# Macaron transformer block with two feed-forwards, dilated attention and depthwise convolution

A Trainium2 kernel in Tile, and a series of changes to it. Each change is traced through the code, then its result is given.

The kernel runs 1280 tokens in ten blocks of 128 through a gated feed-forward, a mixing layer of attention and convolution, and a second feed-forward. Weights and activations are split into `hi` and `lo` F32R parts, and TensorE accumulates their products in PSUM: four one-bank slots in `psg` and two two-bank slots in `psd`. RMS norms and residuals are cut into stages that `step` interleaves with the matmuls, on ScalarE, VectorE and GpSimd, with `x` and `tmp` having two slots each in SBUF. Attention runs scores, transposes, value products and `combine` at fixed lags over 72 (head, group) pairs. Data dependencies and slot releases between tiles order the engines, and `tc.manual_schedule()` keeps each engine's instructions in the order in which the code writes them.

## The inputs

The reference program's inputs, by name, type and shape:

~~~text
x_prompt: float32 [1, 256, 1024]
x_sample: float32 [1, 1024, 1024]
ffn1_pre_g: float32 [1, 1024]
ffn1_w_gu: float32 [1, 1024, 5632]
ffn1_w_down: float32 [1, 2816, 1024]
ffn1_post_g: float32 [1, 1024]
mix_pre_g: float32 [1, 1024]
w_in: float32 [1, 1024, 2560]
conv_w: float32 [1, 31, 1, 512]
conv_b: float32 [1, 512]
conv_ln_g: float32 [1, 512]
conv_ln_b: float32 [1, 512]
w_out: float32 [1, 1024, 1024]
mix_post_g: float32 [1, 1024]
ffn2_pre_g: float32 [1, 1024]
ffn2_w_gu: float32 [1, 1024, 5632]
ffn2_w_down: float32 [1, 2816, 1024]
ffn2_post_g: float32 [1, 1024]
final_g: float32 [1, 1024]
~~~

## The kernel

This version passes the check below.

~~~python
from contextlib import ExitStack
import numpy as np
import concourse.bass as bass
import concourse.tile as tile
from concourse import mybir
from concourse.masks import make_identity
from concourse._compat import with_exitstack
F32 = mybir.dt.float32
F32R = mybir.dt.float32r
AF = mybir.ActivationFunctionType
OP = mybir.AluOpType
PSUM = bass.MemoryType.PSUM
DRAM = bass.MemoryType.DRAM
P = 128
D = 1024
KT = D // P
FF = 2816
NF = FF // P
NS = 1024
NPR = 256
NT = NS + NPR
NB = NT // P
TILES = ((0, 4), (4, 4), (8, 2))
AW = 512
NH = 8
HD = 64
CK = 31
PAD = CK // 2
NEG = -1e30
def tables():
    p = np.arange(P)
    c, j = p // 32, p % 32
    n = np.arange(256)
    ks, kc, kj = n // 128, n // 32 % 4, n % 32
    ki = 32 * ks + kj - 16
    da = np.abs((4 * j + c)[:, None] - (4 * ki + kc)[None])
    near = (da <= 64) * 1
    x = np.arange(384)
    dr = np.abs(x[None] - 128 - p[:, None])
    de = 4 * dr
    def tab(d, mult, slope):
        with np.errstate(divide="ignore"):
            t = np.log(mult.astype(np.float64)) - slope * d
        return np.where(mult > 0, t, NEG).astype(np.float32)
    out = np.zeros((NH, 2, P, 768), np.float32)
    for h in range(NH):
        s = 2.0 ** (-8.0 * (h + 1) / NH)
        for i, ok in enumerate((ki > -99, ki >= 0, ki < 32)):
            out[h, 1, :, 256 * i:256 * i + 256] = tab(da, near * ok[None], s)
        out[h, 0, :, 0:384] = tab(de, (dr <= 64) * 1 + (dr % 4 == 0) * 1, s)
        out[h, 0, :, 384:768] = tab(dr, (dr <= 64) * 1 + (dr % 4 == 0) * 1 + (dr % 16 == 0) * 1, s)
    return out
class Stream:
    def __init__(self, t, units):
        self.t, self.units = t, units
        self.raw, self.w, self.nl, self.nc = {}, {}, 0, 0
    def load_to(self, n):
        while self.nl < min(n, len(self.units)):
            src, shape, _ = self.units[self.nl]
            raw = self.t.wp.tile([P, D], F32, name="raw", tag="raw", bufs=2)
            v = raw if len(shape) == 1 else raw.rearrange("p (a b) -> p a b", a=shape[0])
            self.t.nc.sync.dma_start(v, src)
            self.raw[self.nl] = raw
            self.nl += 1
    def conv_to(self, n):
        nc = self.t.nc
        while self.nc < min(n, len(self.units)):
            i = self.nc
            self.load_to(i + 1)
            raw = self.raw.pop(i)
            pool, tag = self.units[i][2] or (self.t.wp, "w")
            hi = pool.tile([P, D], F32R, name="whi", tag=tag)
            lo = pool.tile([P, D], F32R, name="wlo", tag=tag)
            nc.scalar.activation(hi, raw, AF.Copy)
            nc.vector.tensor_tensor(lo, raw, hi.bitcast(F32), op=OP.subtract)
            self.w[i] = hi, lo
            self.nc += 1
            self.load_to(i + 3)
class Trunk:
    def __init__(self, tc, ctx, a):
        self.tc, self.nc, self.ctx, self.a = tc, tc.nc, ctx, a
        nc = self.nc
        self.const = ctx.enter_context(tc.tile_pool(name="const", bufs=1))
        self.ident = self.const.tile([P, P], F32, name="ident")
        make_identity(nc, self.ident)
        self.mhalf = self.const.tile([P, 1], F32, name="mhalf")
        nc.gpsimd.memset(self.mhalf, -0.5)
        self.zero = self.const.tile([P, 1], F32, name="zero")
        nc.gpsimd.memset(self.zero, 0.0)
        self.hp = ctx.enter_context(tc.tile_pool(name="hp", bufs=1))
        self.stp = ctx.enter_context(tc.tile_pool(name="stp", bufs=4))
        self.tp = ctx.enter_context(tc.tile_pool(name="tp", bufs=2))
        self.psg = ctx.enter_context(tc.tile_pool(name="psg", bufs=4, space=PSUM))
        self.psd = ctx.enter_context(tc.tile_pool(name="psd", bufs=2, space=PSUM))
        self.dp = ctx.enter_context(tc.tile_pool(name="dp", bufs=1, space=DRAM))
        self.hT = {}
        self.stages, self.live, self.ready, self.stale = (), [], [], set()
        self.bg = []
        self.mmn = 0
    def tmp(self, tag, shape=(P, D), dt=F32):
        return self.tp.tile(list(shape), dt, name=tag, tag=tag)
    def bank(self, name):
        return self.psg.tile([P, 512], F32, name=name, tag="g")
    def two_banks(self, name):
        return self.psd.tile([P, D], F32, name=name, tag="d")
    def background(self, us):
        while self.bg and us > 0:
            f, cost, _ = self.bg.pop(0)
            f()
            us -= cost
    def rows(self, prompt, sample, b):
        if b < 8:
            c, h = divmod(b, 2)
            return sample.rearrange("(i c) d -> c i d", c=4)[c, h * P:(h + 1) * P, :]
        return prompt[(b - 8) * P:(b - 7) * P, :]
    def new_hT(self, t):
        n = TILES[t][1] * P
        self.hT[t] = [self.hp.tile([P, KT, n], F32R, name=f"hT{t}{s}", tag=f"h{t}{s}") for s in "hl"]
    def mm3(self, out, lh, rh, first, last):
        mm = self.nc.tensor.matmul
        mm(out, lh[0], rh[0], start=first, stop=False)
        mm(out, lh[0], rh[1], start=False, stop=False)
        mm(out, lh[1], rh[0], start=False, stop=last)
    def rstd(self, src, junk, mul):
        nc = self.nc
        st = self.stp.tile([P, 2], F32, name="st", tag="st", bufs=8)
        nc.scalar.activation(junk, src, AF.Square, accum_out=st[:, 0:1])
        nc.gpsimd.tensor_scalar(st[:, 0:1], st[:, 0:1], 1.0 / (D * mul * mul), 1e-6 / (mul * mul),
                                op0=OP.mult, op1=OP.add)
        nc.gpsimd.tensor_tensor(st[:, 1:2], st[:, 0:1], self.mhalf, op=OP.pow)
        return st[:, 1:2]
    def scaled(self, out, x, r, g):
        self.nc.vector.scalar_tensor_tensor(out, x, r, g, op0=OP.mult, op1=OP.mult)
    def to_hT(self, b, src):
        nc = self.nc
        t = min(b // 4, 2)
        if b == TILES[t][0]:
            self.new_hT(t)
        o = (b - TILES[t][0]) * P
        for i in range(2):
            ps = self.bank("psT").rearrange("p (k m) -> p k m", k=4)
            for k in range(4):
                nc.tensor.transpose(ps[:, k], src[:, (4 * i + k) * P:(4 * i + k + 1) * P], self.ident)
            hi, lo = (z[:, 4 * i:4 * i + 4, o:o + P] for z in self.hT[t])
            nc.scalar.activation(hi, ps, AF.Copy)
            nc.vector.tensor_tensor(lo, ps, hi.bitcast(F32), op=OP.subtract)
    def gain(self, name):
        g = self.tmp("g")
        self.nc.sync.dma_start(g, self.a[name].to_broadcast([P, D]))
        return g
    def chain(self, src, xrows, mul, gpost, gnext, spill=None, out=None):
        nc = self.nc
        V = {}
        def s1(b):
            x = self.tmp("x")
            nc.sync.dma_start(x, xrows(b))
            V[b] = [x, self.tmp("tmp")]
            V[b].append(self.rstd(src(b), V[b][1], mul))
        def s2(b):
            x, tmp, r = V[b]
            self.scaled(tmp, src(b), r, gpost)
            nc.vector.tensor_tensor(x, x, tmp, op=OP.add)
            if spill is not None:
                nc.gpsimd.dma_start(spill[b * P:(b + 1) * P, :], x)
            V[b].append(self.rstd(x, tmp, 1.0))
        def s3(b):
            x, _, _, r = V[b]
            h = self.tmp("tmp")
            self.scaled(h, x, r, gnext)
            V[b] = h
            if out is not None:
                nc.sync.dma_start(out(b), h)
        def s4(b):
            if out is None:
                self.to_hT(b, V[b])
            V.pop(b)
        return s1, s2, s3, s4
    def step(self):
        for i in range(len(self.live)):
            b, k = self.live[i]
            self.stages[k](b)
            self.live[i] = (b, k + 1)
        self.live = [(b, k) for b, k in self.live if k < len(self.stages)]
        if self.ready:
            b = self.ready.pop(0)
            self.stages[0](b)
            if len(self.stages) > 1:
                self.live.append((b, 1))
    def ensure(self, t):
        b1 = sum(TILES[t])
        while any(b < b1 for b, _ in self.live) or any(b < b1 for b in self.ready):
            self.step()
    def finish(self):
        while self.live or self.ready:
            self.step()
    def first(self, gname):
        nc = self.nc
        g = self.gain(gname)
        V = {}
        def s1(b):
            x = self.tmp("x")
            nc.sync.dma_start(x, self.rows(self.a["x_prompt"], self.a["x_sample"], b))
            V[b] = x, self.tmp("tmp")
            V[b] += (self.rstd(x, V[b][1], 1.0),)
        def s2(b):
            x, tmp, r = V[b]
            self.scaled(tmp, x, r, g)
            self.to_hT(b, tmp)
        return s1, s2
    def ffn_units(self, w_gu, w_down):
        wgu = w_gu.rearrange("(k p) f -> p k f", p=P)
        units = []
        for f in range(NF):
            units.append((wgu[:, :, f * P:(f + 1) * P], (KT, P), None))
            units.append((wgu[:, :, FF + f * P:FF + (f + 1) * P], (KT, P), None))
            units.append((w_down[f * P:(f + 1) * P, :], (D,), None))
        return units
    def ffn(self, pool, S, base, y, done):
        nc = self.nc
        act, pend = {}, []
        def lo_now():
            while pend:
                pend.pop(0)()
        def gu(f, t):
            n = TILES[t][1] * P
            if f == 0:
                self.ensure(t)
            hh, hl = self.hT[t]
            ps = []
            for s in range(2):
                o = self.bank("psgu")
                wh, wl = (z.rearrange("p (k m) -> p k m", k=KT) for z in S.w[base + 3 * f + s])
                for k in range(KT):
                    self.mm3(o[:, :n], (wh[:, k], wl[:, k]), (hh[:, k, :n], hl[:, k, :n]), k == 0, k == KT - 1)
                ps.append(o)
                if s == 0 or t < 2:
                    self.step()
            S.conv_to(base + 3 * f + 4 + t)
            tag = "c" if t == 2 else ""
            s = pool.tile([P, 512], F32, name="sg", tag="sg", bufs=1)
            ah = pool.tile([P, n], F32R, name="ah", tag="ah" + tag, bufs=1 if tag else 2)
            al = pool.tile([P, n], F32R, name="al", tag="al" + tag, bufs=1 if tag else 2)
            nc.scalar.activation(s[:, :n], ps[0][:, :n], AF.Silu)
            nc.vector.tensor_tensor(s[:, :n], s[:, :n], ps[1][:, :n], op=OP.mult)
            nc.scalar.activation(ah, s[:, :n], AF.Copy)
            pend.append(lambda: nc.vector.tensor_tensor(al, s[:, :n], ah.bitcast(F32), op=OP.subtract))
            act[f, t] = ah, al
        def dn(f, t):
            dh, dl = S.w[base + 3 * f + 2]
            ah, al = act.pop((f, t))
            b0, nb = TILES[t]
            for j in range(nb):
                o = self.two_banks("psd")
                bl = slice(j * P, (j + 1) * P)
                for h in range(2):
                    c = slice(h * 512, (h + 1) * 512)
                    self.mm3(o[:, c], (ah[:, bl], al[:, bl]), (dh[:, c], dl[:, c]), True, True)
                yb = y[b0 + j]
                if f == 0:
                    nc.scalar.activation(yb, o, AF.Copy)
                else:
                    nc.vector.tensor_tensor(yb, yb, o, op=OP.add)
                lo_now()
        L = NF - 1
        for f in range(L):
            gu(f, 0)
            if f:
                dn(f - 1, 2)
            else:
                lo_now()
            gu(f, 1)
            dn(f, 0)
            gu(f, 2)
            dn(f, 1)
        gu(L, 0)
        dn(L - 1, 2)
        lo_now()
        dn(L, 0)
        done(0)
        gu(L, 1)
        lo_now()
        gu(L, 2)
        dn(L, 1)
        done(1)
        lo_now()
        dn(L, 2)
        done(2)
    def w_in_units(self):
        w = self.a["w_in"].rearrange("(k p) f -> p k f", p=P)
        col = lambda c: (w[:, :, c:c + P], (KT, P), None)
        ab = lambda j: [col(3 * AW + j * P), col(4 * AW + j * P)]
        qk = lambda j: [col(j * P), col(AW + j * P)]
        vs = [(w[:, 2 * i:2 * i + 2, 2 * AW:3 * AW], (2, AW), None) for i in range(4)]
        return ab(0) + ab(1) + vs + ab(2) + qk(0) + ab(3) + qk(1) + qk(2) + qk(3)
    def w_in(self, pool, conv_pool, S, base, qd, qb, kd, vd, cv):
        nc = self.nc
        NG = NT + 4 * PAD
        NC = NG - 2 * PAD
        glu, cacc, cpool = {}, {}, []
        def mm_cols(o, u, t):
            n = TILES[t][1] * P
            hh, hl = self.hT[t]
            wh, wl = (z.rearrange("p (k m) -> p k m", k=KT) for z in S.w[base + u])
            for k in range(KT):
                self.mm3(o[:, :n], (wh[:, k], wl[:, k]), (hh[:, k, :n], hl[:, k, :n]), k == 0, k == KT - 1)
            return o[:, :n]
        U_AB, U_V, U_QK = (0, 2, 8, 12), 4, (10, 14, 16, 18)
        def glu_tile(j, t):
            n = TILES[t][1] * P
            self.ensure(t)
            while t == 0 and any(c == j - 2 for _, _, c in self.bg):
                self.background(0.1)
            if t == 0:
                glu[j] = pool.tile([P, NG], F32, name="glu", tag="glu", bufs=2)
                g = glu[j]
                nc.gpsimd.memset(g[:, 0:PAD], 0.0)
                nc.gpsimd.memset(g[:, PAD + NS:3 * PAD + NS], 0.0)
                nc.gpsimd.memset(g[:, NG - PAD:NG], 0.0)
            g = glu[j]
            a = mm_cols(self.bank("psa"), U_AB[j], t)
            self.step()
            b = mm_cols(self.bank("psb"), U_AB[j] + 1, t)
            self.step()
            s = pool.tile([P, 512], F32, name="sig", tag="sig", bufs=1)[:, :n]
            nc.scalar.activation(s, b, AF.Sigmoid)
            if t < 2:
                o = g[:, PAD:PAD + NS].rearrange("p (i c) -> p c i", c=4)[:, 2 * t:2 * t + 2]
                s, a = (z.rearrange("p (c i) -> p c i", c=2) for z in (s, a))
            else:
                o = g[:, 3 * PAD + NS:3 * PAD + NT]
            nc.vector.tensor_tensor(o, s, a, op=OP.mult)
            if t == 2:
                conv(j)
        def conv(j):
            if j == 0:
                self.finish()
                cpool.append(conv_pool())
            acc = cpool[0].tile([P, NC], F32, name="cacc", tag="cacc")
            cacc[j] = acc
            g = glu[j]
            def tap(k):
                w = cv[:, j, k:k + 1]
                if k == 0:
                    return lambda: nc.vector.tensor_scalar(acc, g[:, 0:NC], w, cv[:, j, CK:CK + 1], op0=OP.mult, op1=OP.add)
                return lambda: nc.vector.scalar_tensor_tensor(acc, g[:, k:k + NC], w, acc, op0=OP.mult, op1=OP.add)
            for k in range(CK):
                self.bg.append((tap(k), 1.45 if k else 0.8, j))
        def qk_tile(j, isk, t):
            n = TILES[t][1] * P
            ps = mm_cols(self.bank("psqk"), U_QK[j] + isk, t)
            s = self.tmp("x", (P, 2, 512), F32R)[:, :, :n]
            sc = 1.0 if isk else HD ** -0.5
            nc.scalar.activation(s[:, 0], ps, AF.Copy, scale=sc)
            nc.vector.scalar_tensor_tensor(s[:, 1], ps, sc, s[:, 0].bitcast(F32), op0=OP.mult, op1=OP.subtract)
            dst = (kd if isk else qd)[:, j * P:(j + 1) * P, TILES[t][0] * P:TILES[t][0] * P + n]
            nc.gpsimd.dma_start(dst.rearrange("s f t -> f s t"), s.bitcast(F32))
            if not isk and t < 2:
                z = self.tmp("tmp", (P, 2, 8, 2, 32), F32R)
                for i in range(2):
                    nc.scalar.activation(z[:, i].rearrange("p b c j -> p c b j"),
                                         s[:, i].rearrange("p (c b j) -> p c b j", c=2, b=8).bitcast(F32), AF.Copy)
                dst = qb[:, j * P:(j + 1) * P, :].rearrange("s f (b c j) -> f s b c j", b=8, c=4)
                for i in range(2):
                    nc.gpsimd.dma_start(dst[:, i, :, 2 * t:2 * t + 2, :], z[:, i].bitcast(F32))
        def v_block(b):
            t = min(b // 4, 2)
            bl = slice((b - TILES[t][0]) * P, (b - TILES[t][0] + 1) * P)
            hh, hl = self.hT[t]
            ps = self.bank("psv")
            for k in range(KT):
                wh, wl = (z.rearrange("p (k m) -> p k m", k=2)[:, k % 2] for z in S.w[base + U_V + k // 2])
                self.mm3(ps, (hh[:, k, bl], hl[:, k, bl]), (wh, wl), k == 0, k == KT - 1)
            s = self.tmp("tmp", (P, NH, 2, HD), F32R)
            ps = ps.rearrange("p (h d) -> p h d", h=NH)
            nc.scalar.activation(s[:, :, 0], ps, AF.Copy)
            nc.vector.tensor_tensor(s[:, :, 1], ps, s[:, :, 0].bitcast(F32), op=OP.subtract)
            nc.gpsimd.dma_start(vd[b * P:(b + 1) * P, :], s.rearrange("p h s d -> p (h s d)").bitcast(F32))
        S.conv_to(base + 4)
        for j, t in ((0, 0), (1, 0), (0, 1), (0, 2), (1, 1), (1, 2)):
            glu_tile(j, t)
            if j and t:
                S.conv_to(base + 5 + t)
                self.background(6 if t == 1 else 2)
        S.conv_to(base + 8)
        for b in range(NB):
            v_block(b)
            self.background(4.4)
            if b == NB - 3:
                S.conv_to(base + 9)
        def glu_all(j):
            for t in range(3):
                glu_tile(j, t)
                S.conv_to(base + U_AB[j] + 3 + min(t, 1))
                self.background(7.5 if t < 2 else 3)
        def qk_all(j):
            for isk in range(2):
                for t in range(3):
                    qk_tile(j, isk, t)
                    if t == 1:
                        S.conv_to(base + U_QK[j] + isk + 3)
                    self.background(4 if t < 2 else 1.5)
        S.conv_to(base + 10)
        glu_all(2)
        qk_all(0)
        glu_all(3)
        for j in range(1, 4):
            qk_all(j)
        self.background(1e9)
        return cacc
    def conv_norm(self, cacc, cv):
        nc = self.nc
        for t in range(3):
            b0, nb = TILES[t]
            nrm = []
            for b in range(b0, b0 + nb):
                ps = self.bank("pscn")
                for j in range(4):
                    if b < 8:
                        c, h = divmod(b, 2)
                        src = cacc[j][:, 0:NS].rearrange("p (i c) -> p c i", c=4)[:, c, h * P:(h + 1) * P]
                    else:
                        o = NS + 2 * PAD + (b - 8) * P
                        src = cacc[j][:, o:o + P]
                    nc.tensor.transpose(ps[:, j * P:(j + 1) * P], src, self.ident)
                st = self.stp.tile([P, 12], F32, name="bn", tag="bn")
                nc.vector.bn_stats(st[:, 0:6], ps)
                nc.vector.bn_aggr(st[:, 6:8], st[:, 0:6])
                nc.gpsimd.tensor_scalar(st[:, 8:9], st[:, 7:8], 1e-5, None, op0=OP.add)
                nc.gpsimd.tensor_tensor(st[:, 9:10], st[:, 8:9], self.mhalf, op=OP.pow)
                if (b - b0) % 2 == 0:
                    x = self.tmp("x", (P, 2, 512))
                x_ = x[:, (b - b0) % 2]
                nc.vector.tensor_scalar(x_, ps, st[:, 6:7], st[:, 9:10], op0=OP.subtract, op1=OP.mult)
                nrm.append(x_)
            n = nb * P
            for jj in range(2):
                pt = self.two_banks("pscT").rearrange("p (j n) -> p j n", j=2)
                for j in range(2):
                    for i in range(nb):
                        nc.tensor.transpose(pt[:, j, i * P:(i + 1) * P], nrm[i][:, (2 * jj + j) * P:(2 * jj + j + 1) * P], self.ident)
                s = self.tmp("tmp", (P, 2, 512))[:, :, :n]
                for j in range(2):
                    q = 2 * jj + j
                    nc.scalar.activation(s[:, j], pt[:, j, :n], AF.Silu, scale=cv[:, q, CK + 1:CK + 2], bias=cv[:, q, CK + 2:CK + 3])
                hi, lo = (z[:, 4 + 2 * jj:6 + 2 * jj, :] for z in self.hT[t])
                nc.scalar.activation(hi, s, AF.Copy)
                nc.vector.tensor_tensor(lo, s, hi.bitcast(F32), op=OP.subtract)
    def attn(self, qk, pool, rpool, qd, qb, kd, vd):
        nc = self.nc
        mm = nc.tensor.matmul
        H = {}
        KW = 288
        bufs = []
        for i in range(2):
            q = qk[i].tile([P, NT + NS], F32R, name=f"qS{i}")
            k = [qk[i].tile([P, 4 * KW + NPR], F32R, name=f"k{z}{i}") for z in "HL"]
            v = pool.tile([P, 19, P], F32R, name=f"v{i}")
            for z in k:
                nc.vector.tensor_copy(z[:, 0:4 * KW].rearrange("p (c i) -> p c i", c=4)[:, :, 0:16], self.zero[:, :, None].to_broadcast([P, 4, 16]))
                nc.vector.tensor_copy(z[:, 0:4 * KW].rearrange("p (c i) -> p c i", c=4)[:, :, 272:288], self.zero[:, :, None].to_broadcast([P, 4, 16]))
            nc.vector.tensor_copy(v[:, 10:19:8, :], self.zero[:, :, None].to_broadcast([P, 2, P]))
            bufs.append((q, k, v))
        def load_qk(h):
            d = H.setdefault(h, {})
            q, k, d["v"] = bufs[h % 2]
            f = slice(h * HD, (h + 1) * HD)
            for s in range(2):
                o = slice(s * HD, (s + 1) * HD)
                nc.sync.dma_start(q[o, 0:NT].bitcast(F32), qd[s, f, :])
                nc.sync.dma_start(q[o, NT:].bitcast(F32), qb[s, f, :])
                for i in range(2):
                    nc.sync.dma_start(k[i][o, 0:4 * KW].rearrange("p (c i) -> p c i", c=4)[:, :, 16:272].bitcast(F32),
                                      kd[i, f, 0:NS].rearrange("p (c i) -> p c i", c=4))
                    nc.sync.dma_start(k[i][o, 4 * KW:].bitcast(F32), kd[i, f, NS:])
            d["q"], d["k"] = q, k
        def load_tab(h, i):
            t = self.tmp("g", (P, 768))
            nc.sync.dma_start(t, self.a["tab"][h, i])
            H.setdefault(h, {})["tab", i] = t
        def load_v(h):
            v = bufs[h % 2][2].bitcast(F32)
            vh = vd[:, h * P:(h + 1) * P]
            nc.sync.dma_start(v[:, 0:10, :], vh.rearrange("(b p) d -> p b d", p=P))
            for c in range(4):
                vc = vh[c * 256:(c + 1) * 256, :]
                nc.sync.dma_start(v[c * 32:(c + 1) * 32, 11:18, :], vc[16:240, :].rearrange("(j i) d -> i j d", i=32))
                nc.sync.dma_start(v[c * 32 + 16:(c + 1) * 32, 10, :], vc[0:16, :])
                nc.sync.dma_start(v[c * 32:c * 32 + 16, 18, :], vc[240:256, :])
        def qk_group(h, g):
            d = H[h]
            if g == 0:
                d["st"] = self.stp.tile([P, 36], F32, name="ast", tag="ast", bufs=3)
                d["nm"] = self.stp.tile([P, 18], F32, name="anm", tag="anm", bufs=3)
                d["P"] = {}
            ps = self.bank("pss").rearrange("p (u n) -> p u n", u=2)
            pt = rpool.tile([P, 2, 256], F32, name="pr", tag="pr", bufs=8)
            st, nm = d["st"], d["nm"]
            for i in range(2):
                u = 2 * g + i
                if g < 5:
                    cols = u * P
                    lh = d["q"][:, cols:cols + P]
                    k0 = g * KW + 16 if g < 4 else 4 * KW
                    rh = [z[:, k0:k0 + 256] for z in d["k"]]
                    t0 = (384 if g == 4 else 0) + P * (1 - i)
                    tab = d["tab", 0][:, t0:t0 + 256]
                    o = ps[:, i]
                else:
                    b = u - 10
                    lh = d["q"][:, NT + b * P:NT + (b + 1) * P]
                    rh = [bass.AP(tensor=z.tensor, offset=z.offset + 32 * b, ap=[z.ap[0], [32, 2], [KW, 4], [1, 32]]) for z in d["k"]]
                    t0 = 256 if b == 0 else 512 if b == 7 else 0
                    tab = d["tab", 1][:, t0:t0 + 256]
                    o = ps[:, i].rearrange("p (s c j) -> p s c j", s=2, c=4)
                mm(o, lh, rh[0], start=True, stop=False)
                mm(o, lh, rh[1], start=False, stop=True)
                nc.vector.tensor_tensor_reduce(out=pt[:, i], in0=ps[:, i], in1=tab, scale=1.0, scalar=NEG, op0=OP.add,
                                               op1=OP.max, accum_out=st[:, 2 * u:2 * u + 1])
                d["P"][u] = pt[:, i]
            nc.vector.tensor_scalar(nm[:, 2 * g:2 * g + 2], st[:, 4 * g:4 * g + 4:2], -1.0, None, op0=OP.mult)
            for i in range(2):
                u = 2 * g + i
                nc.scalar.activation(d["P"][u], d["P"][u], AF.Exp, bias=nm[:, u:u + 1], accum_out=st[:, 2 * u + 1:2 * u + 2])
            if g == 4:
                nc.vector.reciprocal(nm[:, 8:10], st[:, 17:21:2])
                for i in range(2):
                    nc.vector.tensor_scalar(d["P"][8 + i], d["P"][8 + i], nm[:, 8 + i:9 + i], None, op0=OP.mult)
                if h + 1 < NH:
                    load_tab(h + 1, 0)
            if g == 8:
                if h + 1 < NH:
                    load_tab(h + 1, 1)
                if h + 2 < NH:
                    load_qk(h + 2)
                merge(h)
        def merge(h):
            d = H[h]
            st = d["st"]
            ps = self.bank("psm")
            nc.tensor.transpose(ps[:36, :P], st, self.ident)
            sb = pool.tile([36, P], F32, name="asb", tag="asb", bufs=2)
            nc.scalar.activation(sb, ps[:36, :P], AF.Copy)
            sd = self.dp.tile([36, P], F32, name=f"sd{h}")
            nc.sync.dma_start(sd, sb)
            z = pool.tile([32, 4, 32], F32, name="az", tag="az", bufs=2)
            for i in range(2):
                nc.sync.dma_start(z[:, i, :], sd[0:16, :].rearrange("(c h s) (r j) -> s c h r j", h=2, s=2, j=32)[i])
                nc.sync.dma_start(z[:, 2 + i, :], sd[20:36, :].rearrange("(b s) (c j) -> s c b j", s=2, j=32)[i])
            y = pool.tile([32, 4, 32], F32, name="ay", tag="ay", bufs=2)
            v = nc.vector
            v.tensor_tensor(y[:, 3, :], z[:, 0, :], z[:, 2, :], op=OP.max)
            for i in range(2):
                v.tensor_tensor(y[:, i, :], z[:, 2 * i, :], y[:, 3, :], op=OP.subtract)
            nc.scalar.activation(y[:, 0:2, :], y[:, 0:2, :], AF.Exp)
            for i in range(2):
                v.tensor_tensor(z[:, 2 * i + 1, :], z[:, 2 * i + 1, :], y[:, i, :], op=OP.mult)
            v.tensor_tensor(y[:, 3, :], z[:, 1, :], z[:, 3, :], op=OP.add)
            v.reciprocal(y[:, 2, :], y[:, 3, :])
            for i in range(2):
                v.tensor_tensor(y[:, i, :], y[:, i, :], y[:, 2, :], op=OP.mult)
            fd = self.dp.tile([2, NS], F32, name=f"fd{h}")
            nc.sync.dma_start(fd.rearrange("s (p j) -> p s j", j=32), y[:, 0:2, :])
            if h % 2 == 0:
                d["F"] = [self.tmp("x"), self.tmp("x")]
            else:
                d["F"] = H[h - 1]["F"]
            o = (h % 2) * HD
            for i in range(2):
                nc.sync.dma_start(d["F"][i][o:o + HD, :], fd[i:i + 1, :].to_broadcast([HD, NS]))
        def evac(ps):
            hi = rpool.tile([P, 512], F32R, name="ph", tag="ph", bufs=3)
            lo = rpool.tile([P, 512], F32R, name="pl", tag="pl", bufs=3)
            nc.scalar.activation(hi, ps, AF.Copy)
            nc.vector.tensor_tensor(lo, ps, hi.bitcast(F32), op=OP.subtract)
            return hi, lo
        def tr(ps, c0, x):
            nc.tensor.transpose(ps[:, c0:c0 + P], x, self.ident)
        def band(h, j, side):
            return H[h]["P"][10 + j - side][:, side * P:(side + 1) * P]
        GROUPS = ["c0", "c1", "c2", "c3", "pr", (2, 4), (6, 0, 8), (1, 3), (5, 7)]
        def t_group(h, g):
            d = H[h]
            ps = self.bank("pst")
            k = GROUPS[g]
            if g < 5:
                for kb in range(2):
                    for i in range(2):
                        tr(ps, kb * 256 + i * P, d["P"][2 * g + i][:, kb * P:(kb + 1) * P])
            elif g == 6:
                tr(ps, 0, band(h, 6, 1))
                tr(ps, P, band(h, 6, 0))
                tr(ps, 256, band(h, 0, 0))
                tr(ps, 384, band(h, 8, 1))
            else:
                for i, j in enumerate(k):
                    tr(ps, i * 256, band(h, j, 1))
                    tr(ps, i * 256 + P, band(h, j, 0))
            d["T", g] = evac(ps)
        def pv(out, d, blk, T, c0, n, first, last):
            vh, vl = d["v"][:, blk, 0:HD], d["v"][:, blk, HD:P]
            hi, lo = (z[:, c0:c0 + n] for z in T)
            mm(out, vh, hi, start=first, stop=False)
            mm(out, vl, hi, start=False, stop=False)
            mm(out, vh, lo, start=False, stop=last)
        def pv_group(h, g):
            d = H[h]
            T = d.pop(("T", g))
            kt, o = h // 2, (h % 2) * HD
            if g == 0:
                d["OB"] = self.two_banks("ob")
            if g < 4:
                out = d["OB"][:HD, g * 256:(g + 1) * 256]
                for kb in range(2):
                    pv(out, d, 2 * g + kb, T, kb * 256, 256, kb == 0, kb == 1)
                if g == 3:
                    if h % 2 == 0:
                        d["t"] = [pool.tile([P, NS], F32, name="to", tag="to", bufs=2) if h % 4 else self.tmp("tmp") for _ in range(2)]
                    else:
                        d["t"] = H[h - 1]["t"]
                    nc.scalar.activation(d["t"][1][o:o + HD, :], d["OB"][:HD, :], AF.Copy)
            elif g == 4:
                op = self.bank("op")[:HD, 0:256]
                for kb in range(2):
                    pv(op, d, 8 + kb, T, kb * 256, 256, kb == 0, kb == 1)
                hi, lo = (z[o:o + HD, kt, :] for z in self.hT[2])
                nc.scalar.activation(hi, op, AF.Copy)
                nc.vector.tensor_tensor(lo, op, hi.bitcast(F32), op=OP.subtract)
            else:
                if g == 5:
                    d["OA"] = self.two_banks("oa")
                oa = d["OA"]
                def two(j, c0):
                    a, z = (j - 1) * P, (j + 1) * P
                    if j == 4:
                        pv(oa[:HD, a:a + P], d, 10 + j, T, c0, P, False, False)
                        pv(oa[:HD, a + P:z], d, 10 + j, T, c0 + P, P, True, False)
                    else:
                        pv(oa[:HD, a:z], d, 10 + j, T, c0, 256, j == 2, j in (3, 7))
                if g == 6:
                    two(6, 0)
                    pv(oa[:HD, 0:P], d, 10, T, 256, P, False, False)
                    pv(oa[:HD, 7 * P:8 * P], d, 18, T, 384, P, False, False)
                else:
                    for i, j in enumerate(GROUPS[g]):
                        two(j, i * 256)
                if g == 8:
                    nc.scalar.activation(d["t"][0][o:o + HD, :].rearrange("p (c b j) -> p c b j", c=4, b=8),
                                         oa[:HD, :].rearrange("p (b c j) -> p c b j", b=8, c=4), AF.Copy)
        def combine(h):
            d = H[h]
            if h % 2:
                kt = h // 2
                ta, tb = d["t"]
                fb, fa = d["F"]
                nc.gpsimd.tensor_tensor(tb, tb, fb, op=OP.mult)
                nc.gpsimd.tensor_tensor(ta, ta, fa, op=OP.mult)
                nc.vector.tensor_tensor(ta, ta, tb, op=OP.add)
                for t in range(2):
                    hi, lo = (z[:, kt, :] for z in self.hT[t])
                    x = ta[:, t * 512:(t + 1) * 512]
                    nc.scalar.activation(hi, x, AF.Copy)
                    nc.vector.tensor_tensor(lo, x, hi.bitcast(F32), op=OP.subtract)
        seq = [(h, g) for h in range(NH) for g in range(9)]
        LAG, LAG2 = 4, 2
        load_qk(0)
        load_tab(0, 0)
        load_tab(0, 1)
        load_v(0)
        load_qk(1)
        load_v(1)
        for i in range(len(seq) + LAG + LAG2 + 6):
            if i < len(seq):
                h, g = seq[i]
                qk_group(h, g)
            if 0 <= i - LAG < len(seq):
                t_group(*seq[i - LAG])
            if 0 <= i - LAG - LAG2 < len(seq):
                h, g = seq[i - LAG - LAG2]
                pv_group(h, g)
                if g == 8 and h + 2 < NH:
                    load_v(h + 2)
            z = i - LAG - LAG2 - 5
            if 0 <= z < len(seq) and seq[z][1] == 8:
                combine(seq[z][0])
    def w_out(self, S, base, stages, new_hT):
        nc = self.nc
        ps = {}
        def half(b, ks):
            t = min(b // 4, 2)
            bl = slice((b - TILES[t][0]) * P, (b - TILES[t][0] + 1) * P)
            hh, hl = self.mix[t]
            if b not in ps:
                ps[b] = self.two_banks("pso")
            for k in ks:
                wh, wl = S.w[base + (k + 4) % 8]
                for h in range(2):
                    c = slice(h * 512, (h + 1) * 512)
                    self.mm3(ps[b][:, c], (hh[:, k, bl], hl[:, k, bl]), (wh[:, c], wl[:, c]), k == 4, k == 3)
        self.pso = ps
        return half
def run(self):
    nc, tc, a = self.nc, self.tc, self.a
    x2d = self.dp.tile([NT, D], F32, name="x2d")
    x3d = self.dp.tile([NT, D], F32, name="x3d")
    qd = self.dp.tile([2, AW, NT], F32, name="qd")
    qb = self.dp.tile([2, AW, NS], F32, name="qb")
    kd = self.dp.tile([2, AW, NT], F32, name="kd")
    vd = self.dp.tile([NT, NH * P], F32, name="vd")
    xin = lambda b: self.rows(a["x_prompt"], a["x_sample"], b)
    cv = self.const.tile([P, 4, CK + 3], F32, name="cv")
    def pool_(name, **kw):
        m = tc.tile_pool(name=name, reuse_waits="tile", **{"bufs": 1, **kw})
        p = m.__enter__()
        return p, lambda: m.__exit__(None, None, None)
    wp, wp_x = pool_("wp", bufs=10, side="right")
    self.wp = wp
    units = self.ffn_units(a["ffn1_w_gu"], a["ffn1_w_down"])
    b_in = len(units)
    units += self.w_in_units()
    S = Stream(self, units)
    fy, fy_x = pool_("fy")
    fa, fa_x = pool_("fa", side="right")
    y = [fy.tile([P, D], F32, name=f"y{b}") for b in range(NB)]
    self.stages, self.ready = self.first("ffn1_pre_g"), list(range(NB))
    cw = self.tmp("tmp", (CK + 3, AW))
    nc.sync.dma_start(cw[0:CK], a["conv_w"][0, :, 0, :])
    for i, n in enumerate(("conv_b", "conv_ln_g", "conv_ln_b")):
        nc.sync.dma_start(cw[CK + i:CK + i + 1], a[n])
    ps = self.bank("pscv")
    for j in range(4):
        nc.tensor.transpose(ps[:, j * (CK + 3):(j + 1) * (CK + 3)], cw[:, j * P:(j + 1) * P], self.ident[:CK + 3, :CK + 3])
    nc.vector.tensor_copy(cv.rearrange("p j k -> p (j k)"), ps[:, 0:4 * (CK + 3)])
    self.finish()
    gp = self.gain("ffn1_post_g")
    gn = self.gain("mix_pre_g")
    def done1(t):
        if t == 0:
            self.stages = self.chain(lambda b: y[b], xin, 0.5, gp, gn, spill=x2d)
        self.ready += range(TILES[t][0], sum(TILES[t]))
    S.conv_to(3)
    self.ffn(fa, S, 0, y, done1)
    fa_x()
    wg, wg_x = pool_("wg", side="right")
    L = {}
    def conv_pool():
        fy_x()
        L["qk"], L["qk_x"] = pool_("qk0")
        L["wc"], L["wc_x"] = pool_("wc", bufs=4)
        return L["wc"]
    cacc = self.w_in(wg, conv_pool, S, b_in, qd, qb, kd, vd, cv)
    wg_x()
    wp_x()
    for t in range(3):
        self.new_hT(t)
    self.mix = dict(self.hT)
    self.conv_norm(cacc, cv)
    L["wc_x"]()
    pool, pa_x = pool_("att")
    rpool, pr_x = pool_("attr", side="right")
    self.attn((L["qk"], rpool), pool, rpool, qd, qb, kd, vd)
    pr_x()
    pa_x()
    L["qk_x"]()
    self.wp, wp_x = pool_("wp2", bufs=10, side="right")
    pool, po_x = pool_("wo", bufs=6)
    units = [(a["w_out"][k * P:(k + 1) * P, :], (D,), (pool, "wo") if i < 3 else None)
             for i, k in enumerate((4, 5, 6, 7, 0, 1, 2, 3))]
    b_f2 = len(units)
    units += self.ffn_units(a["ffn2_w_gu"], a["ffn2_w_down"])
    S = Stream(self, units)
    gp = self.gain("mix_post_g")
    gn = self.gain("ffn2_pre_g")
    half = self.w_out(S, 0, None, None)
    s1, s2, s3, s4 = self.chain(lambda b: self.pso[b], lambda b: x2d[b * P:(b + 1) * P, :], 1.0, gp, gn, spill=x3d)
    self.stages = (lambda b: (s1(b), s2(b)), s3, s4)
    S.conv_to(8)
    half(0, range(4, 8))
    half(1, range(4, 8))
    for b in range(NB):
        if b > 1:
            half(b, range(4, 8))
        half(b, range(4))
        self.ready.append(b)
        self.step()
    po_x()
    fy, fy_x = pool_("fy2")
    fa, fa_x = pool_("fa2", side="right")
    y = [fy.tile([P, D], F32, name=f"yy{b}") for b in range(NB)]
    S.conv_to(b_f2 + 3)
    def done2(t):
        if t == 0:
            gp = self.gain("ffn2_post_g")
            gn = self.gain("final_g")
            self.stages = self.chain(lambda b: y[b], lambda b: x3d[b * P:(b + 1) * P, :], 0.5, gp, gn,
                                     out=lambda b: self.rows(a["out_0"], a["out_1"], b))
        self.ready += range(TILES[t][0], sum(TILES[t]))
    self.ffn(fa, S, b_f2, y, done2)
    self.finish()
    fa_x()
    fy_x()
    wp_x()
Trunk.run = run
_INS = ["x_prompt", "x_sample", "ffn1_pre_g", "ffn1_w_gu", "ffn1_w_down", "ffn1_post_g", "mix_pre_g", "w_in", "conv_w",
        "conv_b", "conv_ln_g", "conv_ln_b", "w_out", "mix_post_g", "ffn2_pre_g", "ffn2_w_gu", "ffn2_w_down",
        "ffn2_post_g", "final_g"]
_OUTS = [((1, NPR, D), "float32"), ((1, NS, D), "float32")]
def kernel(**inputs):
    import concourse.bacc as bacc
    from concourse.bass_utils import run_bass_kernel_spmd
    nc = bacc.Bacc("TRN2", target_bir_lowering=False, num_devices=1)
    arrays, a = {}, {}
    for name in _INS + ["tab"]:
        v = tables() if name == "tab" else np.ascontiguousarray(inputs[name])
        arrays[f"in_{name}_dram"] = v
        a[name] = nc.dram_tensor(f"in_{name}_dram", v.shape, mybir.dt.from_np(v.dtype), kind="ExternalInput").ap()
    for i, (shape, dtype) in enumerate(_OUTS):
        a[f"out_{i}"] = nc.dram_tensor(f"out_{i}_dram", shape, mybir.dt.from_np(np.dtype(dtype)), kind="ExternalOutput").ap()
    for n in ("x_prompt", "x_sample", "ffn1_w_gu", "ffn1_w_down", "w_in", "w_out", "ffn2_w_gu", "ffn2_w_down", "out_0", "out_1"):
        a[n] = a[n][0]
    with tile.TileContext(nc) as tc, ExitStack() as ctx:
        ctx.enter_context(tc.manual_schedule())
        Trunk(tc, ctx, a).run()
    r = run_bass_kernel_spmd(nc, [arrays], core_ids=[0])
    return tuple(r.results[0][f"out_{i}_dram"] for i in range(len(_OUTS)))
~~~

## The check

Each version is built for the chip and then run in the instruction-level simulator with its race detector on. The run must end, and the outputs must be finite and agree with the reference within bounds. A version can fail by a data race (a PSUM bank conflict among them), a semaphore race, a deadlock, NaN or inf, wrong values, a read of memory that it has not written, or a refusal by the build. The simulator fills memory that was never written with NaN and refuses most reads of bytes that still belong to an earlier tile. Tile gives a tile its slot at its first write; tiles of one tag take their slots in the order in which the code first writes them, while other ready work may be reordered; a deadlock over slots is found when the kernel is built.

## Change 1, to the kernel above

~~~diff
--- before.py
+++ after.py
@@ -818,7 +818,6 @@
     for n in ("x_prompt", "x_sample", "ffn1_w_gu", "ffn1_w_down", "w_in", "w_out", "ffn2_w_gu", "ffn2_w_down", "out_0", "out_1"):
         a[n] = a[n][0]
     with tile.TileContext(nc) as tc, ExitStack() as ctx:
-        ctx.enter_context(tc.manual_schedule())
         Trunk(tc, ctx, a).run()
     r = run_bass_kernel_spmd(nc, [arrays], core_ids=[0])
     return tuple(r.results[0][f"out_{i}_dram"] for i in range(len(_OUTS)))
~~~

The call to `tc.manual_schedule()` is removed, so the kernel is built under Tile's default scheduling. Two things are to be checked: whether matmuls that share a bank, such as those into `oa`, keep the order that their `start` flags rely on, and whether the slots of tags such as `x`, `tmp`, `g` and `d` can still all be granted in the order of first writes.

`two(2, 0)` opens bank 0 of `oa` with `start`. Columns 384–511 and 0–127 follow without it, find cleared bits and overwrite. `j == 4` opens bank 1 at column 512, and the odd `j` add onto columns already written. All these matmuls write one tile, and matmuls into one bank of one tile get an edge in traced order (queue order only, no wait), so the scheduler cannot swap them. The two `start`s into one `pss` bank are held apart by the same edges.

Without the manual order, an instruction waiting for a slot holds back no other ready work, so the written order of each engine can no longer form a circle; data and tag order still could. `pso[b + 2]` needs `s2(b)`, and `x` of block `b + 2` needs `s3(b)`; both are written earlier. `tmp` of block 2 needs the eight transposes of `s4(0)`, which fill two of four `psg` banks and need no `hT` slot. The new `hT` waits for `half(3, ...)`, whose `d` slot `s2(1)` frees. `merge(2)` waits for `combine(1)`, which needs only the first pair's tiles. `load_tab(h + 1, i)` follows the last read of `tab` for `h`. Apart from these places and their repeats for later blocks and heads, a tile's last access is written before the next first write into its slot. Every slot is granted.

Verdict: it passes the check.

Result: the version passed the check.

## Change 2, to the kernel above

~~~diff
--- before.py
+++ after.py
@@ -771,8 +771,7 @@
     gp = self.gain("mix_post_g")
     gn = self.gain("ffn2_pre_g")
     half = self.w_out(S, 0, None, None)
-    s1, s2, s3, s4 = self.chain(lambda b: self.pso[b], lambda b: x2d[b * P:(b + 1) * P, :], 1.0, gp, gn, spill=x3d)
-    self.stages = (lambda b: (s1(b), s2(b)), s3, s4)
+    self.stages = self.chain(lambda b: self.pso[b], lambda b: x2d[b * P:(b + 1) * P, :], 1.0, gp, gn, spill=x3d)
     S.conv_to(8)
     half(0, range(4, 8))
     half(1, range(4, 8))
~~~

The `w_out` phase now runs `s1` and `s2` as separate pipeline stages, giving four stages instead of three. Two things are to be checked: whether `s2(b)`, now one step later, finishes reading `pso[b]` before `half(b + 2, range(4, 8))` needs its `psd` slot, and whether the two-slot tags `x` and `tmp` can serve every block in flight across the four stages.

The step of iteration b now runs `s4(b - 3)`, `s3(b - 2)`, `s2(b - 1)` and `s1(b)`. So `s2(b)`, the last reader of `pso[b]`, stands at the end of iteration b + 1, and `half(b + 2, range(4, 8))` opens iteration b + 2. The release precedes the new first write and waits for nothing behind it. `s4(0)` comes in iteration 3, after both calls of `half(3, ...)`, so `self.mix[0]` has no reader left in later code when the new `hT` tile wants its slot; `s4(4)` stands likewise after `half(7, ...)`.

`x` lives from `s1(b)` to `s3(b)`. `s3(b)` runs in the same step as `s1(b + 2)` and before it, so two slots suffice.

In a steady step, `tmp` holds the result of `s3(b - 3)` and the scratch of block b - 1. `s4(b - 3)` frees the first, and `s3(b - 2)` takes that slot. `s2(b - 1)` frees the second, and `s1(b)` takes it. Both tags are served by earlier work in the same step. `s2(9)` runs in the first step inside `ffn`, before `dn(0, 0)` asks for a `d` slot.

Verdict: it passes the check.

Result: the version passed the check.

## Change 3, on top of change 2

~~~diff
--- before.py
+++ after.py
@@ -136,14 +136,13 @@
         t = min(b // 4, 2)
         if b == TILES[t][0]:
             self.new_hT(t)
+        ps = self.two_banks("psT").rearrange("p (k m) -> p k m", k=KT)
+        for k in range(KT):
+            nc.tensor.transpose(ps[:, k], src[:, k * P:(k + 1) * P], self.ident)
         o = (b - TILES[t][0]) * P
-        for i in range(2):
-            ps = self.bank("psT").rearrange("p (k m) -> p k m", k=4)
-            for k in range(4):
-                nc.tensor.transpose(ps[:, k], src[:, (4 * i + k) * P:(4 * i + k + 1) * P], self.ident)
-            hi, lo = (z[:, 4 * i:4 * i + 4, o:o + P] for z in self.hT[t])
-            nc.scalar.activation(hi, ps, AF.Copy)
-            nc.vector.tensor_tensor(lo, ps, hi.bitcast(F32), op=OP.subtract)
+        hi, lo = (z[:, :, o:o + P] for z in self.hT[t])
+        nc.scalar.activation(hi, ps, AF.Copy)
+        nc.vector.tensor_tensor(lo, ps, hi.bitcast(F32), op=OP.subtract)
     def gain(self, name):
         g = self.tmp("g")
         self.nc.sync.dma_start(g, self.a[name].to_broadcast([P, D]))
@@ -561,7 +560,7 @@
             fd = self.dp.tile([2, NS], F32, name=f"fd{h}")
             nc.sync.dma_start(fd.rearrange("s (p j) -> p s j", j=32), y[:, 0:2, :])
             if h % 2 == 0:
-                d["F"] = [self.tmp("x"), self.tmp("x")]
+                d["F"] = [self.tmp("x"), pool.tile([P, NS], F32, name="fa", tag="fa", bufs=1)]
             else:
                 d["F"] = H[h - 1]["F"]
             o = (h % 2) * HD
@@ -614,7 +613,7 @@
                     pv(out, d, 2 * g + kb, T, kb * 256, 256, kb == 0, kb == 1)
                 if g == 3:
                     if h % 2 == 0:
-                        d["t"] = [pool.tile([P, NS], F32, name="to", tag="to", bufs=2) if h % 4 else self.tmp("tmp") for _ in range(2)]
+                        d["t"] = [self.tmp("tmp"), self.tmp("tmp")]
                     else:
                         d["t"] = H[h - 1]["t"]
                     nc.scalar.activation(d["t"][1][o:o + HD, :], d["OB"][:HD, :], AF.Copy)
@@ -631,15 +630,16 @@
                 oa = d["OA"]
                 def two(j, c0):
                     a, z = (j - 1) * P, (j + 1) * P
+                    even = j % 2 == 0
                     if j == 4:
-                        pv(oa[:HD, a:a + P], d, 10 + j, T, c0, P, False, False)
-                        pv(oa[:HD, a + P:z], d, 10 + j, T, c0 + P, P, True, False)
+                        pv(oa[:HD, a:a + P], d, 10 + j, T, c0, P, even, not even)
+                        pv(oa[:HD, a + P:z], d, 10 + j, T, c0 + P, P, even, not even)
                     else:
-                        pv(oa[:HD, a:z], d, 10 + j, T, c0, 256, j == 2, j in (3, 7))
+                        pv(oa[:HD, a:z], d, 10 + j, T, c0, 256, even, not even)
                 if g == 6:
                     two(6, 0)
-                    pv(oa[:HD, 0:P], d, 10, T, 256, P, False, False)
-                    pv(oa[:HD, 7 * P:8 * P], d, 18, T, 384, P, False, False)
+                    pv(oa[:HD, 0:P], d, 10, T, 256, P, True, False)
+                    pv(oa[:HD, 7 * P:8 * P], d, 18, T, 384, P, True, False)
                 else:
                     for i, j in enumerate(GROUPS[g]):
                         two(j, i * 256)
@@ -776,11 +776,11 @@
     half(0, range(4, 8))
     half(1, range(4, 8))
     for b in range(NB):
-        if b > 1:
-            half(b, range(4, 8))
         half(b, range(4))
         self.ready.append(b)
         self.step()
+        if b + 2 < NB:
+            half(b + 2, range(4, 8))
     po_x()
     fy, fy_x = pool_("fy2")
     fa, fa_x = pool_("fa2", side="right")
~~~

`to_hT` now transposes into one two-bank tile, attention changes its `F` and `t` buffers and its `oa` flags, and `w_out` issues `half(b + 2, range(4, 8))` early. Two things are to be checked: whether `pso` and `psT` can share the two `d` slots without a circular wait through `s1`, `s2` and `s4`, and whether each `start` into `oa` preserves written bits that later accumulation needs.

`half(4, range(4, 8))` ends iteration 2 and needs the `d` slot of `pso[2]` or `pso[3]`. `s2(2)` follows `s4(0)` on VectorE, and `s4(0)` needs transposes into `psT` that stand on TensorE behind that `half`: a circle in `w_out`. In `oa`, j = 4 and block 10 set `start` again in bank 0 after j = 2. By the Trainium skill, "PSUM — Partial Sum Buffer", this clears the bits of the whole bank in the quadrants written, so j = 1 and j = 3 overwrite earlier sums.

`attn` precedes `w_out`, and its slots fail at build, before any value exists. `t` of heads 0 and 1 holds both `tmp` slots until `combine(1)`, at i = 28. At i = 27, `pv_group(2, 3)` first writes the next `t[1]` on ScalarE and waits. Each engine keeps its written order. At i = 28, VectorE's `lo` in `t_group(2, 6)` needs a `hi` behind that wait, and the add of `combine(1)` follows `lo`. No `tmp` slot is freed; `load_tab(4, 0)` starves for `g` because VectorE has stopped.

Verdict: it deadlocks.

Result: the version deadlocked.

~~~text
DeadlockException: Deadlock detected!
Tile tmp_9593 (needed by I-9594, InstActivation from kernel.py::619) is waiting for a slot of tag 'tmp' (without tag= or offset=, a tile's tag is its name) of pool 'tp' (bufs=2); all of that tag's slots are held by tmp_8974, tmp_8975.
Tile g_9704 (needed by I-9705, InstDMACopy from kernel.py::477) is waiting for a slot of tag 'g' (without tag= or offset=, a tile's tag is its name) of pool 'tp' (bufs=2); all of that tag's slots are held by g_9386, g_9507.
If the tiles on a line above must be live at the same time, raise bufs= for their tag or give some of them another tag.
  line 819, in kernel: with tile.TileContext(nc) as tc, ExitStack() as ctx:
~~~

## Change 4, to the kernel above

~~~diff
--- before.py
+++ after.py
@@ -782,6 +782,8 @@
         half(b, range(4))
         self.ready.append(b)
         self.step()
+        if b + 2 < NB:
+            half(b + 2, range(4, 8))
     po_x()
     fy, fy_x = pool_("fy2")
     fa, fa_x = pool_("fa2", side="right")
~~~

The `w_out` loop gains a call `half(b + 2, range(4, 8))` after each step, while the existing call at the start of iterations with `b > 1` stays. Two things are to be checked: whether the repeated `half(b, range(4, 8))` leaves each product counted once in `pso[b]`, and whether the early call can get its `psd` slot while later `half` calls still read `self.mix`.

`half` allocates only `if b not in ps`, so the repeated call for b > 1 writes the same `pso[b]`. On the chip, its k = 4 product has `start`, which clears the written bits of each 512-column bank and overwrites the earlier partial sum. k = 5 to 7 and then `half(b, range(4))` add, so there each of the eight products counts once.

The early `half(4, range(4, 8))` ends iteration 2 and needs a third `d` slot, while `pso[2]` and `pso[3]` hold both. `pso[2]` is freed by `s1(2)` and `s2(2)`, written after `s4(0)` in that step. `s4(0)` first writes the new `h0h` tile on ScalarE. Its one slot is held by `self.mix[0]`, which both `half(3, ...)` calls of iteration 3 still read.

Under `tc.manual_schedule()` each engine follows the written order. TensorE waits at `pso[4]` ahead of those two calls. ScalarE waits at `h0h` ahead of the `AF.Square` of `s1(2)`. VectorE waits at the subtract of `s4(0)` ahead of `s3(1)`, so `x` for block 3 starves too. Each wait needs work behind another, and the build deadlocks.

Verdict: it deadlocks.

Result: the version deadlocked.

~~~text
DeadlockException: Deadlock detected!
Tile x_11652 (needed by I-11653, InstDMACopy from kernel.py::156) is waiting for a slot of tag 'x' (without tag= or offset=, a tile's tag is its name) of pool 'tp' (bufs=2); all of that tag's slots are held by x_11444, x_11549.
Tile hT0h_11531 (needed by I-11538, InstActivation from kernel.py::145) is waiting for a slot of tag 'h0h' of pool 'hp' (bufs=1); all of that tag's slots are held by hT0h_8518.
Tile pso_11563 (needed by I-11564, InstMatmult from kernel.py::121) is waiting for a slot of tag 'd' of pool 'psd' (bufs=2); all of that tag's slots are held by pso_11393, pso_11458.
If the tiles on a line above must be live at the same time, raise bufs= for their tag or give some of them another tag.
  line 822, in kernel: with tile.TileContext(nc) as tc, ExitStack() as ctx:
~~~

## Change 5, to the kernel above

~~~diff
--- before.py
+++ after.py
@@ -561,7 +561,7 @@
             fd = self.dp.tile([2, NS], F32, name=f"fd{h}")
             nc.sync.dma_start(fd.rearrange("s (p j) -> p s j", j=32), y[:, 0:2, :])
             if h % 2 == 0:
-                d["F"] = [self.tmp("x"), self.tmp("x")]
+                d["F"] = [self.tmp("x"), pool.tile([P, NS], F32, name="fa", tag="fa", bufs=1)]
             else:
                 d["F"] = H[h - 1]["F"]
             o = (h % 2) * HD
@@ -614,7 +614,7 @@
                     pv(out, d, 2 * g + kb, T, kb * 256, 256, kb == 0, kb == 1)
                 if g == 3:
                     if h % 2 == 0:
-                        d["t"] = [pool.tile([P, NS], F32, name="to", tag="to", bufs=2) if h % 4 else self.tmp("tmp") for _ in range(2)]
+                        d["t"] = [self.tmp("tmp"), self.tmp("tmp")]
                     else:
                         d["t"] = H[h - 1]["t"]
                     nc.scalar.activation(d["t"][1][o:o + HD, :], d["OB"][:HD, :], AF.Copy)
~~~

The second `F` tile moves to a one-slot tag `fa`, and every head pair now takes both `t` tiles from tag `tmp`. Two things are to be checked: whether the next pair's `t` can get `tmp` slots although `combine` of the previous pair is issued after its first write, and whether `fa` is free of `combine` reads before `merge` reloads it.

The loop index of pair (h, g) is 9h + g; `pv_group` trails it by 6 and `combine` by 11. Heads 0 and 1 share the two `t` tiles that hold both `tmp` slots. `pv_group(2, 3)`, at i = 27, first writes the next `t[1]` with `nc.scalar.activation`. `combine(1)`, which must release the old pair, comes at i = 28. `tc.manual_schedule()` keeps each engine's written order, so ScalarE stops at i = 27. At i = 28, `t_group(2, 6)` stands before `combine(1)`: its `hi` is behind the stopped activation, and VectorE waits for `hi` to compute `lo`. The add `nc.vector.tensor_tensor(ta, ta, tb, op=OP.add)` is behind that `lo`, so neither `tmp` slot is freed. VectorE also never reaches `qk_group(3, 4)`, so `load_tab(4, 0)` finds both `g` slots held by head 3's tables.

`merge(2)` reloads `fa` at i = 26. The only read of the old `fa` is GpSimd's product in `combine(1)`. GpSimd's work in `attn` is only the two products of each odd head's `combine`, and the inputs of both in `combine(1)` are written by i = 23, so they run and free `fa`. This place holds; the circle over `tmp` remains.

Verdict: it deadlocks.

Result: the version deadlocked.

~~~text
DeadlockException: Deadlock detected!
Tile tmp_9653 (needed by I-9654, InstActivation from kernel.py::620) is waiting for a slot of tag 'tmp' (without tag= or offset=, a tile's tag is its name) of pool 'tp' (bufs=2); all of that tag's slots are held by tmp_9034, tmp_9035.
Tile g_9764 (needed by I-9765, InstDMACopy from kernel.py::478) is waiting for a slot of tag 'g' (without tag= or offset=, a tile's tag is its name) of pool 'tp' (bufs=2); all of that tag's slots are held by g_9446, g_9567.
If the tiles on a line above must be live at the same time, raise bufs= for their tag or give some of them another tag.
  line 820, in kernel: with tile.TileContext(nc) as tc, ExitStack() as ctx:
~~~
